# A change to a kernel

A Trainium2 kernel in raw Bass. Each change is traced through the code before it is run; then its result is given, and at the end why.

## The inputs

From the reference program:

~~~python
D_MODEL = 1024
BATCH = 1
SEQ = 128
DEPTH = 1
DEC_BATCH = 1
DEC_SEQ = 512
PAST_LEN = 256
GRID_W = 64
RET_HEADS = 4
RET_KD = D_MODEL // 8
RET_VD = D_MODEL // 4
RET_CHUNK = 128
DIFF_HEADS = 8
DIFF_HD = D_MODEL // 16
Q_BLOCK = 128
ROPE_BASE = 10000.0
N_GROUPS = 4
EXPERTS_PER_GROUP = 8
N_EXPERTS = N_GROUPS * EXPERTS_PER_GROUP
EXPERT_TOP_K = 2
EXPERT_FF = D_MODEL // 4
NORM_EPS = 1e-6
RET_QK_W = RET_HEADS * RET_KD
RET_V_W = RET_HEADS * RET_VD
DIFF_QK_W = DIFF_HEADS * 2 * DIFF_HD
DIFF_V_W = DIFF_HEADS * 2 * DIFF_HD
IN_WIDTHS = (RET_QK_W, RET_QK_W, RET_V_W, RET_V_W, DIFF_QK_W, DIFF_QK_W, DIFF_V_W, D_MODEL, D_MODEL)
IN_SPLITS = tuple(sum(IN_WIDTHS[:i + 1]) for i in range(len(IN_WIDTHS) - 1))
IN_W = sum(IN_WIDTHS)
kernel_name = 'hybrid_retention_diffattn_hmoe_diffusion_step'
F32 = jnp.float32
~~~

The reference program's inputs, by name, type and shape:

~~~text
x_prompt: float32 [1, 128, 1024]
x_sample: float32 [1, 512, 1024]
cache_diff_k: float32 [1, 1, 256, 8, 2, 64]
cache_diff_v: float32 [1, 1, 256, 8, 128]
state_ret_fwd: float32 [1, 1, 4, 128, 256]
state_ret_bwd: float32 [1, 1, 4, 128, 256]
c: float32 [1, 1024]
c_ctx: float32 [1024]
w_ada: float32 [1, 1024, 6144]
b_ada: float32 [1, 6144]
norm1_g: float32 [1, 1024]
norm2_g: float32 [1, 1024]
w_in: float32 [1, 1024, 8192]
ret_decay_fwd: float32 [1, 4]
ret_decay_bwd: float32 [1, 4]
ret_norm_g: float32 [1, 1024]
diff_lambda_q1: float32 [1, 64]
diff_lambda_k1: float32 [1, 64]
diff_lambda_q2: float32 [1, 64]
diff_lambda_k2: float32 [1, 64]
diff_subln_g: float32 [1, 128]
w_ret_o: float32 [1, 1024, 1024]
w_diff_o: float32 [1, 1024, 1024]
w_o: float32 [1, 1024, 1024]
router_group_w: float32 [1, 1024, 4]
router_group_b: float32 [1, 4]
router_expert_w: float32 [1, 1024, 32]
router_expert_b: float32 [1, 32]
moe_w_gate: float32 [1, 32, 1024, 256]
moe_w_up: float32 [1, 32, 1024, 256]
moe_w_down: float32 [1, 32, 256, 1024]
final_norm_g: float32 [1024]
~~~

## The kernel

This version passes the check below. Parts that the changes do not touch are left out, as marked.

~~~python
from contextlib import ExitStack
import numpy as np
import concourse.bass as bass
from concourse import mybir
F32 = mybir.dt.float32
F32R = mybir.dt.float32r
I32 = mybir.dt.int32
U32 = mybir.dt.uint32
ALU = mybir.AluOpType
ACT = mybir.ActivationFunctionType
AXX = mybir.AxisListType.X
P = 128
D = 1024
KC = D // P
NT = 5
PT = NT - 1
# ... lines 17 to 19 left out
AH, DH = 8, 64
CTX = 256
KEYS = 512 + CTX
GRP, EPG, NE, FF = 4, 8, 32, 256
BLK = 64
PAIRS = NE // 2
OVER = 20
SLOTS = (NE + OVER) * BLK
NPAIR = (NE + OVER) // 2
EPS = 1e-6
BIG = 1e30
def host_constants():
# ... lines 32 to 35 left out
    parts["ident"] = np.eye(P, dtype=np.float32)
# ... lines 37 to 49 left out
    parts = {k: parts[k] for k in ("rel_f", "rel_b", "on_f", "on_b", "pos_f", "pos_b", "ident", "kpos", "cos", "sin")}
# ... lines 51 to 56 left out
    r["before"] = (i[:, None] < i[None, :]) * 1.0
    r["ones"] = np.ones((P, P))
# ... lines 59 to 73 left out
def build(nc, a, o, coff, roff, nconst, nroute):
    ctx = ExitStack()
    with ctx:
# ... lines 77 to 85 left out
        arena = sb("arena", [P, 198 * KB])
# ... lines 87 to 93 left out
        setup_n = coff["ident"][0]
# ... lines 95 to 136 left out
        x1 = tiles(0, NT, D)
# ... lines 138 to 140 left out
        h2T = at(142, KC * NT * P).rearrange("p (k t) -> p k t", k=KC)
        scale2, shift2 = tiles(162, 2, D), tiles(170, 2, D)
        h2, square2 = tiles(130, 2, D), at(138, D)
        route = at(118, nroute)
        R = lambda k: route[:, roff[k][0]:roff[k][1]]
        rw = at(124, KC * 36).rearrange("p (k n) -> p k n", k=KC)
        rb = at(125.5, 36)
        n2_row = at(126, D)
# ... lines 149 to 157 left out
        fin_t = tiles(28, 2, D)
        scr_at = [178]
        def scratch(n):
            v = at(scr_at[0], n)
            scr_at[0] += -(-n // 8) / 32
            return v
        logits = scratch(NT * 36).rearrange("p (t n) -> p t n", t=NT)
        g_max, g_idx, g_sum, p_top = [scratch(NT) for _ in range(4)]
        g_eq, g_hot, g_diff = [scratch(NT * GRP).rearrange("p (t n) -> p t n", t=NT) for _ in range(3)]
        e_m, e_eq = [scratch(NT * NE).rearrange("p (t n) -> p t n", t=NT) for _ in range(2)]
        hot = scratch(2 * NT * NE).rearrange("p (k t n) -> p k t n", k=2, t=NT)
        e_max, e_idx = scratch(2 * NT).rearrange("p (k t) -> p k t", k=2), scratch(2 * NT).rearrange("p (k t) -> p k t", k=2)
        e_x, e_den = scratch(NT), scratch(NT)
# ... lines 171 to 177 stand in the diff
        cmp_p = scratch(2 * NT * (NPAIR - 1)).rearrange("p (x m) -> p x m", m=NPAIR - 1)
        hot_all = scratch(2 * NT * P)
        hot_pos = hot_all.rearrange("p (x n) -> p x n", n=P)
        low_p = hot_all[:, 0:NE * NE].rearrange("p (e f) -> p e f", e=NE)
        val_pair = scratch(2 * NT * NPAIR).rearrange("p (x n) -> p x n", n=NPAIR)
        ov_cmp = scratch(OVER * NE).rearrange("p (j e) -> p j e", j=OVER)
        ov_f, n_ov_f = scratch(OVER), scratch(1)
        assert scr_at[0] <= 198, scr_at[0]
        row_idx = sb("row_idx", [P, NPAIR], U32)
        idx_now = sb("idx_now", [P, 1], U32)
        y_idx = sb("y_idx", [P, 2 * NT], U32)
        w_tok = sb("w_tok", [P, 2, NT])
        ov_exp, n_ov = sb("ov_exp", [P, OVER], I32), sb("n_ov", [P, 1], I32)
        ssq, msq, rstd = sb("ssq", [P, NT]), sb("msq", [P, NT]), sb("rstd", [P, NT])
# ... lines 192 to 208 left out
        B = lambda i: ps[:, i, :]
        psf = ps[:].rearrange("p b n -> p (b n)")
        score = [psf[:, 2 * N512:2 * N512 + KEYS], psf[:, 2 * N512 + KEYS:2 * N512 + 2 * KEYS]]
        h2_dram = nc.dram_tensor("h2_rows", [NT * P, D], F32).ap()
# ... lines 213 to 219 left out
        WHOLE = ["wr0", "wr1", "wd0", "wd1", "wo0", "wo1"]
# ... lines 221 to 231 left out
        plan = []
        dense = []
        def put_dense(*item):
            plan.append(("dense", len(dense)))
            dense.append(item)
        def emit(item):
            if item[0] == "cv":
                plan.append(item)
            else:
                put_dense(*item)
        def unit(s, hh):
            out = []
            i = unit_at[(s, hh)]
            for t in range(NT):
                out.append(("mm", s, t, hh))
                if t == 2 and i + 1 < N_SPLIT:
                    out.append(("cv", i + 1))
# ... lines 249 to 251 left out
        plan.append(("cv", 0))
        for t in range(2):
            for half in range(2):
                put_dense("T4", "h", t, half)
        ada_k = [(r, k) for r in (1, 2) for k in range(KC)]
        n = 0
        for item in [x for s in ("rq", "rk", "rv0", "rv1") for x in section(s)]:
# ... lines 259 to 261 left out
            if item[1] == "rq" and item[3] == 0 and item[2] + 2 < NT:
                for half in range(2):
                    put_dense("T4", "h", item[2] + 2, half)
            n += 1
            if n % 2 == 0 and ada_k:
                plan.append(("ada",) + ada_k.pop(0))
# ... lines 268 to 282 left out
        for item in [x for s in ("dq0", "dk0", "dv0") for x in section(s)]:
            emit(item)
            if item[0] != "cv":
                if n % 2:
                    plan.extend(gaps.get(n // 2, []))
                n += 1
        plan.append(("ret_end",))
        for s, hh, half in (("rg0", 0, None), ("rg0", 1, None), ("rg1", 0, 0), ("rg1", 1, 1)):
            for item in unit(s, hh):
                emit(item)
                if half is not None and item[0] == "mm" and item[2]:
                    put_dense("T4", "o", item[2] - 1, half)
            if half is not None:
                put_dense("T4", "o", PT, half)
        def prep(h, i):
            put_dense("T4", "prep", h, i)
        steps = [(h, t) for h in range(AH) for t in range(NT)]
        def attention(half, work):
            for i in range(3):
                prep(4 * half, i)
            mine = [s for s in range(len(steps)) if steps[s][0] // 4 == half]
            extra = {4 * half + h: [(4 * half + h + 1, i) for i in range(3)] for h in range(3)}
            share = [work[len(work) * j // len(mine):len(work) * (j + 1) // len(mine)] for j in range(len(mine))]
            for j, s in enumerate(mine):
                h, t = steps[s]
                plan.append(("S", s))
# ... lines 309 to 312 left out
                plan.append(("AT", s))
                if j:
                    plan.append(("PV", s - 1))
            plan.append(("PV", mine[-1]))
        attention(0, [x for s in ("gr0", "gr1", "gd0", "gd1") for x in section(s)])
        for s in ["dq1", "dk1", "dv1"]:
            for item in section(s):
                emit(item)
        attention(1, [x for s in ("wr0", "wr1") for x in section(s)])
        plan.append(("att_end",))
        for s in ("wd0", "wd1"):
            for t in range(NT):
                if s == "wd0":
                    put_dense("T4", "od", t, 0)
                    put_dense("T4", "od", t, 1)
                put_dense("mm", s, t, None)
# ... lines 329 to 337 stand in the diff
            if kind == "T4":
                return "A" if what == "prep" or n % 2 == 0 else "D"
            return "D" if what[:2] in ("rg", "wr", "wd", "wo") else "A"
        count = {"A": 0, "D": 0}
        freed = []
        for n in range(len(dense)):
            e = final_engine(n)
            count[e] += 1
            freed.append((e, count[e]))
        rope_at = {}
        for item in dense:
            if item[0] == "mm" and item[1][:2] in ("dq", "dk") and item[2] < PT and item[3] == 1:
                rope_at[item[1:3]] = len(rope_at) + 1
        gate_at = {}
        for item in dense:
# ... lines 353 to 355 left out
        for item in dense:
# ... lines 357 to 359 left out
        unit_end = {n: unit_at[(item[1], item[3])] for n, item in enumerate(dense) if item[0] == "mm" and item[2] == PT}
# ... lines 361 to 366 left out
        for e in plan:
# ... lines 368 to 383 left out
        pe_dense, freed_a, freed_d = sem("pe_dense"), sem("freed_a"), sem("freed_d")
# ... lines 385 to 389 left out
        pe_scores, max_ready, exp_done, mixed_ready = sem("pe_scores"), sem("max_ready"), sem("exp_done"), sem("mixed_ready")
# ... lines 391 to 393 left out
        pe_at, at_read, pe_pv, pv_read = sem("pe_at"), sem("at_read"), sem("pe_pv"), sem("pv_read")
        od_scaled, x1_ready = sem("od_scaled"), sem("x1_ready")
        st_mod, st_ret, st_kv = sem("st_mod"), sem("st_ret"), [sem("st_kv0"), sem("st_kv1")]
        st_fill = sem("st_fill")
        st_h2 = [sem("st_h2_0"), sem("st_h2_1")]
        ld_x1, ld_g1, ld_route, ld_row2 = sem("ld_x1"), sem("ld_g1"), sem("ld_route"), sem("ld_row2")
        st_sq2, pool2, h2_ready, pe_h2, h2_read, pe_logits = (sem(x) for x in
            ("st_sq2", "pool2", "h2_ready", "pe_h2", "h2_read", "pe_logits"))
        route_d, route_a, pe_rank, pe_table, idx_ready = (sem(x) for x in
            ("route_d", "route_a", "pe_rank", "pe_table", "idx_ready"))
# ... lines 404 to 410 left out
        (ov_free, ov_idx, ov_x, ov_w, ov_xt, ov_xr, ov_gu, ov_tanh, ov_half, ov_act, ov_aT, ov_ar, ov_dn, ov_ya,
         ov_yd, ov_st, ov_over) = (sem("ov_" + x) for x in ("free", "idx", "x", "w", "xt", "xr", "gu", "tanh", "half",
                                   "act", "aT", "ar", "dn", "ya", "yd", "st", "over"))
# ... lines 414 to 418 left out
        def wait_freed(eng, n):
            e, v = freed[n]
            eng.wait_ge(freed_a if e == "A" else freed_d, v)
# ... lines 422 to 424 left out
        def _(sp):
# ... lines 426 to 474 left out
            def fill_out():
                for i in range(OVER * BLK // (NT * P)):
                    r0 = NE * BLK + i * NT * P
# ... lines 478 to 491 left out
            def gate_out(n):
                _, s, t, hh = dense[n]
                v = spill_at[dense[n][1:]]
# ... lines 495 to 505 left out
            def residual():
# ... lines 507 to 510 left out
                for t in range(NT):
                    src = a["x_prompt"][0] if t == PT else a["x_sample"][0][t * P:(t + 1) * P, :]
                    sp.dma_start(x1[:, t, :], src).then_inc(ld_x1, 16)
# ... lines 514 to 520 left out
            def load_expert(e, slot):
                load_gate_up(e, slot)
                load_down(e, slot)
            for e in plan:
                if e[0] == "ada":
                    i = e[1] * KC + e[2]
                    if i + 2 < 3 * KC:
                        load_ada(i + 2)
                    if i == 3 * KC - 1:
                        mod_out()
                elif e[0] == "U" and e[1] in (3, 4) and e[2] == 1:
                    state_out_dma(e[1] - 3)
                elif e[0] == "ret_end":
                    sp.wait_ge(pe_rt, NT)
# ... lines 535 to 540 stand in the diff
                elif e[0] == "att_end":
                    residual()
                    load_expert(0, 0)
                    load_expert(1, 1)
                elif e[0] == "dense":
                    n = e[1]
                    item = dense[n]
                    if item[1][:2] in ("gr", "gd"):
                        gate_out(n)
                    if n in unit_end:
                        i = unit_end[n]
                        if i + 2 < len(UNITS):
                            load_w(i + 2)
                        if item[1][:2] == "dk" and item[3] == 1:
# ... lines 555 to 562 left out
                        sp.wait_ge(pe_dense, n + 1)
                        load_gates(1, gd_t, ld_gd)
                    elif n == last_of["wd1"]:
                        sp.wait_ge(pe_dense, n + 1)
                        sp.dma_start(route, a["route"]).then_inc(ld_route, 16)
                        sp.dma_start(rw[:, :, 0:GRP], a["router_group_w"][0].rearrange("(k p) n -> p k n", p=P)).then_inc(ld_route, 16)
                        sp.dma_start(rw[:, :, GRP:36], a["router_expert_w"][0].rearrange("(k p) n -> p k n", p=P)).then_inc(ld_route, 16)
                        sp.dma_start(rb[:, 0:GRP], a["router_group_b"][0].partition_broadcast(P)).then_inc(ld_route, 16)
                        sp.dma_start(rb[:, GRP:36], a["router_expert_b"][0].partition_broadcast(P)).then_inc(ld_route, 16)
                        sp.dma_start(n2_row, a["norm2_g"][0].partition_broadcast(P)).then_inc(ld_route, 16)
                    elif item == ("T4", "m", PT, 1):
                        sp.wait_ge(pe_dense, n + 1)
                        for i in range(2):
                            sp.dma_start(scale2[:, i, :], mod_dram[i, 4 * D:5 * D].partition_broadcast(P)).then_inc(ld_row2, 16)
# ... lines 577 to 585 stand in the diff
            load_expert(3, 3)
            for i in range(2):
                sp.dma_start(g2_rows[:, i, :], mod_dram[i, 5 * D:6 * D].partition_broadcast(P)).then_inc(ld_fin, 16)
            sp.dma_start(fin_row, a["final_norm_g"].partition_broadcast(P)).then_inc(ld_fin, 16)
            def pair_io(p, par, load):
                if load:
                    sp.wait_ge(pe_gu, p + 1)
                    for i in range(2):
                        load_gate_up(2 * p + 4 + i, 2 * par + i)
                    sp.wait_ge(pe_dn, p + 1)
                    for i in range(2):
                        load_down(2 * p + 4 + i, 2 * par + i)
                sp.wait_ge(y_a, p + 1)
                sp.wait_ge(y_d, p + 1)
# ... lines 600 to 608 left out
            with sp.Fori(0, OVER // 2) as j:
                with sp.If(n_over > 2 * j):
                    sp.wait_ge(ov_free, j + 1)
                    for i in range(2):
                        e = sp.value_load(ov_exp[0:1, bass.ds(2 * j + i, 1)], min_val=0, max_val=NE - 1)
# ... lines 614 to 634 left out
        def _(pe):
            ident = C("ident")
            pe.wait_ge(ld_const, 32)
            pe.wait_ge(dve_set, 1)
            pe.transpose(B(7)[:, 0:41], rows[0:41, :], ident[0:41, 0:41]).then_inc(pe_set, 1)
# ... lines 640 to 650 left out
            def mod_columns(r):
# ... lines 652 to 654 left out
                for m in range(4):
                    mm = pe.transpose(B(2)[:, m * P:(m + 1) * P], mod_rows[:, r, m * P:(m + 1) * P], ident)
# ... lines 657 to 660 left out
            def dense_item(n):
                item = dense[n]
# ... lines 663 to 665 left out
                if item[0] == "mm":
                    _, s, t, hh = item
# ... lines 668 to 687 left out
                else:
                    _, what, t, half = item
# ... lines 690 to 717 left out
                    for k in range(4):
                        mm = pe.transpose(out[:, k * P:(k + 1) * P], src[k], ident)
                mm.then_inc(pe_dense, 1)
            def update(e):
                _, u, half, b = e
                dirn, t = UPDATES[u]
                ub, sc = order[e]
                pe.wait_ge(u_keys, u + 1)
                if ub:
                    pe.wait_ge(u_read, ub)
                if b == 4 and sc:
                    pe.wait_ge(sc_masked, sc)
                for i in range(2):
                    h = 2 * half + i
# ... lines 732 to 741 stand in the diff
                        mod_columns(e[1])
                elif e[0] == "U":
                    update(e)
                elif e[0] == "RT":
                    t = e[1]
                    if n_rt:
                        pe.wait_ge(rt_read, n_rt)
                    if n_rt == 0:
                        pe.wait_ge(mod_cols, 3)
                    for h in range(RH):
                        pe.transpose(B(2)[:, h * P:(h + 1) * P], rq[:, t, h * P:(h + 1) * P], ident)
                    for h in range(RH):
                        mm = pe.transpose(B(3)[:, h * P:(h + 1) * P], rk[:, t, h * P:(h + 1) * P], ident)
                    mm.then_inc(pe_rt, 1)
                    n_rt += 1
                elif e[0] == "SC":
# ... lines 758 to 762 left out
                    for h in range(RH):
                        mm = pe.matmul(B(4)[:, h * P:(h + 1) * P], rkT[:, h * P:(h + 1) * P], rqT[:, h * P:(h + 1) * P],
                                       start=(h == 0), stop=(h == RH - 1), skip_group_check=True)
                    mm.then_inc(pe_sc, 1)
                elif e[0] == "O":
# ... lines 768 to 776 left out
                    for h in range(RH):
                        out = B(5 + h // 2)[:, (h % 2) * RV:(h % 2 + 1) * RV]
                        mm = pe.matmul(out, sm[:, h * P:(h + 1) * P], rv[:, t, h * RV:(h + 1) * RV],
                                       start=(h % 2 == 0), stop=(t == PT and h % 2 == 1), skip_group_check=True)
                        if t != PT:
                            pe.matmul(out, qf[:, h * P:(h + 1) * P], state_f[:, h * RV:(h + 1) * RV],
                                      start=False, stop=False, skip_group_check=True)
                            mm = pe.matmul(out, qb[:, h * P:(h + 1) * P], states_b[:, t, h * RV:(h + 1) * RV],
                                           start=False, stop=(h % 2 == 1), skip_group_check=True)
                    mm.then_inc(pe_o, 1)
                elif e[0] == "S":
                    s = e[1]
                    h, t = steps[s]
# ... lines 790 to 797 left out
                    for c in range(2):
# ... lines 799 to 802 left out
                        for lo, hi in spans:
                            keys = kT[h % 2][:, lo:hi] if t < PT else kT[h % 2][:, KEYS:KEYS + P]
                            mm = pe.matmul(score[c][:, lo:hi], q, keys, start=True, stop=True, skip_group_check=True)
                    mm.then_inc(pe_scores, 1)
                elif e[0] == "AT":
                    s = e[1]
                    h, t = steps[s]
                    pe.wait_ge(mixed_ready, s + 1)
                    if s:
                        pe.wait_ge(at_read, s)
                    else:
                        pe.wait_ge(o_read, NT)
                    for k in range(6 if t < PT else 1):
                        mm = pe.transpose(B(5 + k // 4)[:, (k % 4) * P:(k % 4 + 1) * P], mixed[:, k * P:(k + 1) * P], ident)
                    mm.then_inc(pe_at, 1)
                elif e[0] == "PV":
                    s = e[1]
                    h, t = steps[s]
                    c0 = P * (h % 4)
                    pe.wait_ge(at_read, s + 1)
                    if s:
                        pe.wait_ge(pv_read, s)
                    else:
                        pe.wait_ge(u_read, 2 * len(UPDATES))
                    if t == 0:
                        wait_freed(pe, where[("mm", f"dv{h // 4}", PT)])
                    if t == PT:
                        mm = pe.matmul(B(7)[:, 0:P], mixedT[s % 2][:, 0:P], dv[:, PT, c0:c0 + P], start=True, stop=True)
                    else:
                        for k in range(6):
# ... lines 833 to 865 stand in the diff
            mm.then_inc(pe_table, 1)
            def gathered(slot):
                for k in range(KC):
                    mm = pe.transpose(B(k // 4)[:, (k % 4) * P:(k % 4 + 1) * P], xg[:, slot, k * P:(k + 1) * P], ident)
                return mm
            def gate_up(slot, e0, bank_at):
                for k in range(KC):
                    for i in range(2):
                        mm = pe.matmul(B(bank_at)[BLK * i:BLK * (i + 1), :], xgT[slot][:, k, BLK * i:BLK * (i + 1)],
                                       w_gu[e0 + i][:, k, :, :].rearrange("p g f -> p (g f)"), start=(k == 0), stop=(k == KC - 1))
                return mm
            def hidden(slot):
                for k in range(2):
                    mm = pe.transpose(B(4)[:, k * P:(k + 1) * P], act_a[:, slot, k * P:(k + 1) * P], ident)
# ... lines 880 to 935 left out
        def _(act):
            chain = [0]
            def link(ins):
                chain[0] += 1
                ins.then_inc(act_chain, 1)
                act.wait_ge(act_chain, chain[0])
            act.wait_ge(ld_small, 16 * 16)
            act.activation(rows_t[0:16, :], rows[0:16, :], ACT.Tanh, scale=0.5).then_inc(act_set, 1)
            for t in range(NT):
# ... lines 945 to 948 left out
                act.activation(square_t, xn[:, t, :], ACT.Square, accum_out=ssq[:, t:t + 1]).then_inc(ssq_ready, 1)
# ... lines 950 to 966 left out
            def dense_item(n):
                item = dense[n]
                src = B(n % 2)
                if item[0] == "T4":
                    if freed[n][0] != "A":
                        return
                    _, what, t, half = item
                    act.wait_ge(pe_dense, n + 1)
                    if what == "prep":
                        h, i = t, half
                        if i == 0:
                            if h < 2:
                                act.wait_ge(dve_set, 8)
                            act.copy(qz[h % 2][0:DH, 0, :], src[0:DH, :])
                            ins = act.copy(qz[h % 2][DH:P, 1, :], src[DH:P, :])
                        elif i == 1:
                            ins = act.copy(kT[h % 2][:, 0:512], src)
                        else:
                            act.copy(kT[h % 2][:, 512:KEYS + P], src[:, 0:3 * P])
                            act.copy(qzp[h % 2][0:DH, 0, :], src[0:DH, 3 * P:4 * P])
                            ins = act.copy(qzp[h % 2][DH:P, 1, :], src[DH:P, 3 * P:4 * P])
# ... lines 988 to 1009 left out
                _, s, t, hh = item
# ... lines 1011 to 1033 left out
                    if s[2] == "1" and t == PT:
                        act.wait_ge(st_kv[0], 16 * 2)
                if s == "dq0" and t == 0:
                    act.wait_ge(dve_set, 6)
                dst = {"rq": rq, "rk": rk, "rv": rv, "dq": dq, "dk": dk, "dv": dv}[kind]
                c0 = N256 * hh + (N512 * int(s[2]) if kind == "rv" else 0)
                free(act.copy(dst[:, t, c0:c0 + N256], src), n)
            def high_part(n):
                _, _, t, half = dense[n]
                wait_freed(act, n)
                act.copy(h_hi[:, 4 * half:4 * half + 4, t * P:(t + 1) * P],
                         h_full[:, 4 * half:4 * half + 4, t * P:(t + 1) * P]).then_inc(h_rounded, 1)
            for e in plan:
                if e[0] == "dense":
# ... lines 1048 to 1053 stand in the diff
                    act.copy(w_hi[i % 2][:], w_raw[i % 2]).then_inc(w_rounded, 1)
                elif e[0] == "RT":
                    i = RET.index(e[1])
                    act.wait_ge(pe_rt, i + 1)
                    if i == 0:
                        act.wait_ge(mod_cols, 3)
                        act.wait_ge(st_mod, 16 * 8)
                    else:
                        act.wait_ge(pe_sc, i)
                        if i > 1:
                            act.wait_ge(q_scaled, i - 1)
                    act.copy(rqT, B(2))
                    act.copy(rkT, B(3)).then_inc(rt_read, 1)
                elif e[0] == "O":
                    i = RET.index(e[1])
                    act.wait_ge(pe_o, i + 1)
                    act.copy(ret[:, e[1], 0:N512], B(5))
                    act.copy(ret[:, e[1], N512:D], B(6)).then_inc(o_read, 1)
                elif e[0] == "S":
                    s = e[1]
                    h, t = steps[s]
                    n = KEYS if t < PT else P
                    act.wait_ge(max_ready, s + 1)
                    if s:
                        act.wait_ge(mixed_ready, s)
                    for c in range(2):
                        act.activation(probs[:, c, 0:n], score[c][:, 0:n], ACT.Exp, bias=neg_mx[:, s % 2, c:c + 1],
                                       scale=DH ** -0.5, accum_out=den[:, s % 2, c:c + 1]).then_inc(exp_done, 1)
                elif e[0] == "AT":
                    s = e[1]
                    act.wait_ge(pe_at, s + 1)
                    if steps[s][1] < PT:
                        act.copy(mixedT[s % 2][:, 0:N512], B(5))
                        act.copy(mixedT[s % 2][:, N512:KEYS], B(6)[:, 0:CTX]).then_inc(at_read, 1)
                    else:
                        act.copy(mixedT[s % 2][:, 0:P], B(5)[:, 0:P]).then_inc(at_read, 1)
                elif e[0] == "PV":
                    s = e[1]
                    h, t = steps[s]
                    act.wait_ge(pe_pv, s + 1)
                    if s == 0:
                        act.wait_ge(pe_o, NT)
# ... lines 1096 to 1111 stand in the diff
            act.activation(e_x, e_x, ACT.Exp).then_inc(route_a, 1)
            def pair(p, par):
                act.wait_ge(pe_xt, p + 1)
                for i in range(2):
                    ins = act.copy(xgT[par][:, 4 * i:4 * i + 4, :], B(i).rearrange("p (k n) -> p k n", k=4))
                ins.then_inc(xt_read, 1)
            def pair_gate(p, par):
                act.wait_ge(pe_gu, p + 1)
                act.activation(act_t[:, par, :], B(2 + par)[:, 0:FF], ACT.Tanh, scale=0.5).then_inc(gu_tanh, 1)
            def pair_hidden(p, par):
                act.wait_ge(pe_aT, p + 1)
                act.copy(act_aT[par], B(4)[:, 0:2 * P].rearrange("p (k n) -> p k n", k=2)).then_inc(aT_read, 1)
            def pair_rows(p, par, turn, first=False):
                act.wait_ge(pe_dn, p + 1)
                if not first:
                    act.wait_ge(st_y[par], 16 * turn)
                act.copy(y_out[:, par, 0:N512], B(5)).then_inc(y_a, 1)
# ... lines 1129 to 1146 left out
            with act.Fori(0, OVER // 2) as j:
                with act.If(n_over > 2 * j):
                    act.wait_ge(ov_xt, j + 1)
                    for i in range(2):
                        ins = act.copy(xgT[0][:, 4 * i:4 * i + 4, :], B(i).rearrange("p (k n) -> p k n", k=4))
# ... lines 1152 to 1155 left out
                    act.copy(act_aT[0], B(4)[:, 0:2 * P].rearrange("p (k n) -> p k n", k=2)).then_inc(ov_ar, 1)
                    act.wait_ge(ov_dn, j + 1)
                    act.copy(y_out[:, 0, 0:N512], B(5)).then_inc(ov_ya, 1)
                with act.Else():
                    act.nop()
            for t in range(NT):
                act.wait_ge(y_used, t + 1)
                act.activation(y1[:, t % 2, :], x1[:, t, :], ACT.Square, accum_out=ssq[:, t:t + 1]).then_inc(fin_sq, 1)
        @block.vector
        def _(dve):
            chain = [0]
            def link(ins):
                chain[0] += 1
                ins.then_inc(dve_chain, 1)
                dve.wait_ge(dve_chain, chain[0])
# ... lines 1171 to 1197 left out
            for t in range(NT):
                dve.tensor_scalar(xn[:, t, :], xn[:, t, :], rstd[:, t:t + 1], None, ALU.mult).then_inc(xn_ready, 1)
# ... lines 1200 to 1220 left out
            def dense_item(n):
                item = dense[n]
                src = B(n % 2)
                if item[0] == "T4":
                    if freed[n][0] != "D":
                        return
                    _, what, t, half = item
# ... lines 1228 to 1247 left out
                _, s, t, hh = item
# ... lines 1249 to 1292 left out
                elif kind == "wo":
                    dve.wait_ge(pe_dense, n + 1)
                    dve.wait_ge(ld_x1, 16 * NT)
                    dve.wait_ge(ld_g1, 32)
                    m = merge_t[:, n % 2, :]
                    if n_out[0]:
                        dve.wait_ge(x1_ready, n_out[0])
                    n_out[0] += 1
                    free(dve.tensor_tensor(m, src, g1_rows[:, 1 if t == PT else 0, c0:c0 + N512], ALU.mult), n)
                    wait_freed(dve, n)
                    dve.tensor_tensor(x1[:, t, c0:c0 + N512], x1[:, t, c0:c0 + N512], m, ALU.add).then_inc(x1_ready, 1)
            def low_part(n):
                _, _, t, half = dense[n]
# ... lines 1306 to 1317 stand in the diff
                    dve.tensor_tensor(w_lo[i % 2][:], w_raw[i % 2], w_hi[i % 2][:].bitcast(F32), ALU.subtract).then_inc(w_split, 1)
                elif e[0] == "ada":
                    if e[2] == KC - 1:
                        ada_rows_out(e[1])
                elif e[0] == "U":
                    _, u, half, b = e
                    dirn, t = UPDATES[u]
                    n_read += 1
                    dve.wait_ge(pe_u, n_read)
                    if n_read == 1:
                        dve.wait_ge(ld_state, 32)
                    if t == PT:
                        i = 0 if dirn == "f" else 1
# ... lines 1331 to 1378 left out
                elif e[0] == "S":
                    s = e[1]
                    h, t = steps[s]
# ... lines 1382 to 1384 left out
                    link(dve.tensor_reduce(mx[:, 1:2], score[1][:, 0:n], AXX, ALU.max))
                    dve.tensor_scalar(neg_mx[:, s % 2, :], mx[:], -DH ** -0.5, None, ALU.mult).then_inc(max_ready, 1)
                    dve.wait_ge(exp_done, 2 * s + 2)
                    if s >= 2:
                        dve.wait_ge(pv_read, s - 1)
                    link(dve.reciprocal(rden[:, s % 2, :], den[:, s % 2, :]))
                    link(dve.scalar_tensor_tensor(out=coef[:, s % 2:s % 2 + 1], in0=rden[:, s % 2, 1:2], scalar=neg_lam[:],
                                                  in1=den[:, s % 2, 0:1], op0=ALU.mult, op1=ALU.mult))
                    if s:
                        dve.wait_ge(pe_at, s)
                    if t < PT:
                        dve.scalar_tensor_tensor(out=mixed, in0=probs[:, 1, :], scalar=coef[:, s % 2:s % 2 + 1],
                                                 in1=probs[:, 0, :], op0=ALU.mult, op1=ALU.add).then_inc(mixed_ready, 1)
# ... lines 1398 to 1417 stand in the diff
                return ap.unsqueeze(2).to_broadcast([P, ap.shape[1], n])
# ... lines 1419 to 1425 stand in the diff
            link(dve.tensor_reduce(g_max, lgrp, AXX, ALU.max))
            dve.tensor_tensor(g_diff, lgrp, over_last(g_max, GRP), ALU.subtract).then_inc(route_d, 1)
            def first_hit(eq, values, top, idx, onehot, ramp_n):
                n = ramp_n
                rr = R("ramp32")[:, 0:n].unsqueeze(1).to_broadcast([P, NT, n])
                link(dve.tensor_tensor(eq, values, over_last(top, n), ALU.is_equal))
                link(dve.scalar_tensor_tensor(out=eq, in0=eq, scalar=-100.0, in1=rr, op0=ALU.mult, op1=ALU.add))
                link(dve.tensor_reduce(idx, eq, AXX, ALU.min))
                link(dve.tensor_scalar(idx, idx, 100.0, None, ALU.add))
                link(dve.tensor_tensor(onehot, rr, over_last(idx, n), ALU.is_equal))
            first_hit(g_eq, lgrp, g_max, g_idx, g_hot, GRP)
            link(dve.tensor_scalar(g_hot, g_hot, BIG, BIG, ALU.mult, ALU.subtract))
            link(dve.tensor_tensor(e_m.rearrange("p t (g e) -> p t g e", g=GRP), logits[:, :, GRP:36].rearrange("p t (g e) -> p t g e", g=GRP),
                                   g_hot.unsqueeze(3).to_broadcast([P, NT, GRP, EPG]), ALU.add))
            for k in range(2):
                link(dve.tensor_reduce(e_max[:, k, :], e_m, AXX, ALU.max))
                first_hit(e_eq, e_m, e_max[:, k, :], e_idx[:, k, :], hot[:, k, :, :], NE)
                if k == 0:
                    link(dve.scalar_tensor_tensor(out=e_m, in0=hot[:, 0, :, :], scalar=-2 * BIG, in1=e_m, op0=ALU.mult, op1=ALU.add))
            dve.tensor_tensor(e_x, e_max[:, 1, :], e_max[:, 0, :], ALU.subtract).then_inc(route_d, 1)
            dve.tensor_tensor(e_any, hot[:, 0, :, :], hot[:, 1, :, :], ALU.add).then_inc(route_d, 1)
            dve.wait_ge(route_a, 2)
            link(dve.tensor_reduce(g_sum, g_diff, AXX, ALU.add))
            link(dve.tensor_scalar(e_den, e_x, 1.0, None, ALU.add))
# ... lines 1450 to 1458 stand in the diff
            link(dve.tensor_reduce(over_at, low_p, AXX, ALU.add))
            link(dve.tensor_tensor(over_end, over_at, over, ALU.add))
            def pick(dst, table):
                for k in range(2):
                    ins = dve.tensor_tensor(prod[:, k, :, :], hot[:, k, :, :], table, ALU.mult)
                link(ins)
                link(dve.tensor_reduce(dst.rearrange("p (k t) -> p k t", k=2), prod, AXX, ALU.add))
            pick(rk_s, rank_m)
            pick(ob_s, over_at.unsqueeze(1).to_broadcast([P, NT, NE]))
            link(dve.tensor_tensor(cmp_r, over_last(rk_s, 9), ramp("x64", 2 * NT), ALU.is_ge))
            link(dve.tensor_reduce(qq, cmp_r, AXX, ALU.add))
            link(dve.tensor_scalar(has, qq, 1.0, None, ALU.min))
            ei = e_idx.rearrange("p k t -> p (k t)")
            link(dve.tensor_tensor(ob_s, ob_s, qq, ALU.add))
            link(dve.tensor_tensor(ob_s, ob_s, ei, ALU.subtract))
            link(dve.scalar_tensor_tensor(out=ob_s, in0=ob_s, scalar=NE - 1.0, in1=has, op0=ALU.add, op1=ALU.mult))
# ... lines 1475 to 1483 left out
            for k in range(2):
                ins = dve.tensor_tensor(val_pair[:, k * NT:(k + 1) * NT, :], val_pair[:, k * NT:(k + 1) * NT, :],
                                        over_last(R("token"), NPAIR), ALU.mult)
            ins.then_inc(route_d, 1)
            link(dve.tensor_tensor(ov_cmp, ramp_row(over_end, OVER), over_last(R("ramp20"), NE), ALU.is_le))
            link(dve.tensor_reduce(ov_f, ov_cmp, AXX, ALU.add))
            link(dve.tensor_scalar(ov_f, ov_f, NE - 1.0, None, ALU.min))
            link(dve.tensor_copy(ov_exp[:], ov_f))
            link(dve.tensor_copy(n_ov[:], over_end[:, NE - 1:NE]))
# ... lines 1493 to 1528 left out
            def last(t):
# ... lines 1530 to 1532 left out
                dve.scalar_tensor_tensor(out=fin_t[:, t % 2, :], in0=x1[:, t, :], scalar=rstd[:, t:t + 1], in1=fin_row,
                                         op0=ALU.mult, op1=ALU.mult).then_inc(fin_ready, 1)
            dve.wait_ge(ld_fin, 16 * 3)
            for t in range(NT):
# ... lines 1537 to 1542 left out
                dve.tensor_tensor(x1[:, t, :], x1[:, t, :], acc, ALU.add).then_inc(y_used, 1)
# ... lines 1544 to 1548 left out
        def _(pool):
            chain = [0]
            def link(ins):
                chain[0] += 1
                ins.then_inc(pool_chain, 1)
                pool.wait_ge(pool_chain, chain[0])
            pool.wait_ge(ssq_ready, NT)
            link(pool.tensor_scalar(msq[:], ssq[:], 1.0 / D, EPS, ALU.mult, ALU.add))
            pool.wait_ge(dve_set, 1)
            pool.tensor_tensor(rstd[:], msq[:], neg_half[:, 0:NT], ALU.pow).then_inc(rstd_ready, 1)
# ... lines 1559 to 1571 left out
            for e in plan:
# ... lines 1573 to 1591 left out
                elif e[0] == "att_end":
                    pool.wait_ge(pv_read, len(steps))
# ... lines 1594 to 1599 left out
            def inverse_root(t, done):
                link(pool.tensor_scalar(msq[:, t:t + 1], ssq[:, t:t + 1], 1.0 / D, EPS, ALU.mult, ALU.add))
                pool.tensor_tensor(rstd[:, t:t + 1], msq[:, t:t + 1], neg_half[:, 0:1], ALU.pow).then_inc(done, 1)
            for t in range(NT):
                pool.wait_ge(st_sq2, t + 1)
                inverse_root(t, pool2)
            pool.wait_ge(idx_ready, 1)
            pool.wait_ge(st_h2[0], 16 * 3)
            pool.wait_ge(st_h2[1], 16 * 2)
            for p in range(PAIRS):
                if p >= 2:
                    pool.wait_ge(pe_xt, p - 1)
                pool.indirect_dma_start(xg[:, p % 2, :], None, h2_dram, bass.IndirectOffsetOnAxis(ap=row_idx[:, p:p + 1], axis=0)).then_inc(ld_xg[p % 2], 16)
# ... lines 1613 to 1615 left out
            with pool.Fori(0, OVER // 2) as j:
                with pool.If(n_over > 2 * j):
                    pool.wait_ge(ov_idx, j + 1)
                    pool.sem_inc(ov_take, 1)
                    pool.indirect_dma_start(xg[:, 0, :], None, h2_dram, bass.IndirectOffsetOnAxis(ap=idx_now[:], axis=0)).then_inc(ov_x, 16)
# ... lines 1621 to 1641 left out
def kernel(**inputs):
# ... lines 1643 to 1652 left out
    return tuple(r.results[0][n] for n, _ in _OUTS)
~~~

## The check

Each version is built for the chip and then run in the instruction-level simulator with its race detector on. The run must end, and the outputs must be finite and agree with the reference within bounds. A version can fail by a data race, a semaphore race, a deadlock, NaN or inf, wrong values, a read of memory that it has not written, or a refusal by the build. The simulator fills memory that was never written with NaN and refuses most reads of bytes that still belong to an earlier tile. The race detector takes semaphore waits and drains, with what follows from them, as order. Queue order serves between TensorE's matmuls and transposes, except in the row-tile case below; on another engine it does not order a compute instruction's write after an earlier compute instruction's read, whatever the distance. It also counts as data races, when nothing orders them, two engines on one PSUM bank and 32-partition quadrant, reads included; two matmuls from different row tiles of one tiling mode into one bank and quadrant; and two Pool instructions in which different Q7 cores both read or both write the same 16 partitions, the cores being counted from each operand's start partition. A wait on an engine's compute instruction covers its earlier compute instructions. Most reads of SBUF or PSUM bytes last written under another tensor's name are refused, padding included.

## Change 1, to the kernel above

~~~diff
--- before.py
+++ after.py
@@ -171,7 +171,7 @@
         e_any = scratch(NT * NE).rearrange("p (t n) -> p t n", t=NT)
         rank_m = scratch(NT * NE).rearrange("p (t n) -> p t n", t=NT)
         prod = scratch(2 * NT * NE).rearrange("p (k t n) -> p k t n", k=2, t=NT)
-        cnt, over, over_at, over_end = [scratch(NE) for _ in range(4)]
+        cnt_a, cnt_b, over, over_at, over_end = [scratch(NE) for _ in range(5)]
         cmp9 = scratch(NE * 9).rearrange("p (e m) -> p e m", m=9)
         cmp_r = scratch(2 * NT * 9).rearrange("p (x m) -> p x m", m=9)
         rk_s, ob_s, qq, slot, pair_i, pos_i, has = [scratch(2 * NT) for _ in range(7)]
@@ -329,9 +329,15 @@
         for t in range(NT):
             put_dense("T4", "m", t, 0)
             put_dense("T4", "m", t, 1)
-        for s in ("wo0", "wo1"):
-            for t in range(NT):
-                put_dense("mm", s, t, None)
+        put_dense("mm", "wo0", 0, None)
+        for t in range(NT):
+            if t + 1 < NT:
+                put_dense("mm", "wo0", t + 1, None)
+            put_dense("mm", "wo1", t, None)
+            plan.append(("N", t))
+            if t:
+                plan.append(("R", t - 1))
+        plan.append(("R", NT - 1))
         where = {(item[:3] if item[0] == "mm" else item): n for n, item in enumerate(dense)}
         def final_engine(n):
             kind, what = dense[n][0], dense[n][1]
@@ -535,6 +541,10 @@
                     sp.wait_ge(u_keys, len(UPDATES))
                     load_ctx(0)
                     fill_out()
+                elif e[0] == "N":
+                    t = e[1]
+                    sp.wait_ge(h2_ready, t + 1)
+                    sp.dma_start(h2_dram[t * P:(t + 1) * P, :], h2[:, t % 2, :]).then_inc(st_h2[t % 2], 16)
                 elif e == ("PV", 19):
                     sp.wait_ge(pe_pv, 20)
                     load_ctx(1)
@@ -577,9 +587,6 @@
                             sp.dma_start(shift2[:, i, :], mod_dram[i, 3 * D:4 * D].partition_broadcast(P)).then_inc(ld_row2, 16)
             sp.wait_ge(pe_dense, last_of["wo1"] + 1)
             load_expert(2, 2)
-            for t in range(NT):
-                sp.wait_ge(h2_ready, t + 1)
-                sp.dma_start(h2_dram[t * P:(t + 1) * P, :], h2[:, t % 2, :]).then_inc(st_h2[t % 2], 16)
             sp.wait_ge(idx_ready, 1)
             sp.wait_ge(st_h2[0], 16 * 3)
             sp.wait_ge(st_h2[1], 16 * 2)
@@ -732,10 +739,29 @@
                     mm = pe.matmul(B(b)[:, i * RV:(i + 1) * RV], ks[:, u % 2, h * P:(h + 1) * P],
                                    rv[:, t, h * RV:(h + 1) * RV], start=(i == 0), stop=(i == 1), skip_group_check=True)
                 mm.then_inc(pe_u, 1)
+            def logits_of(t):
+                pe.wait_ge(h2_ready, t + 1)
+                if t:
+                    pe.wait_ge(h2_read, t)
+                else:
+                    pe.wait_ge(at_read, len(steps))
+                for k in range(KC):
+                    mm = pe.transpose(B(5 + k // 4)[:, (k % 4) * P:(k % 4 + 1) * P], h2[:, t % 2, k * P:(k + 1) * P], ident)
+                mm.then_inc(pe_h2, 1)
+                if t == 0:
+                    pe.wait_ge(ld_route, 16 * 6)
+                    pe.wait_ge(mixed_ready, len(steps))
+                pe.wait_ge(h2_read, t + 1)
+                for k in range(KC):
+                    mm = pe.matmul(B(2)[:, t * 36:(t + 1) * 36], h2T[:, k, t * P:(t + 1) * P], rw[:, k, :],
+                                   start=(k == 0), stop=(k == KC - 1), skip_group_check=True)
+                mm.then_inc(pe_logits, 1)
             n_rt = n_sc = n_o = 0
             for e in plan:
                 if e[0] == "dense":
                     dense_item(e[1])
+                elif e[0] == "R":
+                    logits_of(e[1])
                 elif e[0] == "ada":
                     ada(e[1], e[2])
                     if e[2] == KC - 1:
@@ -833,33 +859,9 @@
                             v = dv[:, k, c0:c0 + P] if k < 4 else ctx_v[:, k - 4, c0:c0 + P]
                             mm = pe.matmul(B(7)[:, 0:P], mixedT[s % 2][:, k * P:(k + 1) * P], v, start=(k == 0), stop=(k == 5))
                     mm.then_inc(pe_pv, 1)
-            for t in range(NT):
-                pe.wait_ge(h2_ready, t + 1)
-                if t == 0:
-                    wait_freed(pe, len(dense) - 1)
-                    wait_freed(pe, len(dense) - 2)
-                else:
-                    pe.wait_ge(h2_read, t)
-                for k in range(KC):
-                    mm = pe.transpose(B(k // 4)[:, (k % 4) * P:(k % 4 + 1) * P], h2[:, t % 2, k * P:(k + 1) * P], ident)
-                mm.then_inc(pe_h2, 1)
-                if t == 0:
-                    pe.wait_ge(ld_route, 16 * 6)
-                pe.wait_ge(h2_read, t + 1)
-                if t == 0:
-                    pe.wait_ge(mixed_ready, len(steps))
-                for k in range(KC):
-                    mm = pe.matmul(B(2)[:, t * 36:(t + 1) * 36], h2T[:, k, t * P:(t + 1) * P], rw[:, k, :],
-                                   start=(k == 0), stop=(k == KC - 1), skip_group_check=True)
-            mm.then_inc(pe_logits, 1)
             pe.wait_ge(route_d, 3)
-            for t in range(NT):
-                for u in range(t + 1):
-                    pe.matmul(B(3)[:, t * NE:(t + 1) * NE], R("before") if u == t else R("ones"), e_any[:, u, :],
-                              start=(u == 0), stop=(u == t), skip_group_check=True)
-            for u in range(NT):
-                mm = pe.matmul(B(4)[:, 0:NE], R("ones"), e_any[:, u, :], start=(u == 0), stop=(u == NT - 1))
-            mm.then_inc(pe_rank, 1)
+            pe.matmul(B(3)[:, 0:NT * NE], R("before"), e_any.rearrange("p t n -> p (t n)"), start=True, stop=True)
+            pe.matmul(B(4)[:, 0:NT * NE], R("ones"), e_any.rearrange("p t n -> p (t n)"), start=True, stop=True).then_inc(pe_rank, 1)
             pe.wait_ge(route_d, 4)
             for x in range(2 * NT):
                 mm = pe.matmul(B(5)[:, 0:NPAIR], hot_pos[:, x, :], val_pair[:, x, :], start=(x == 0), stop=(x == 2 * NT - 1))
@@ -1048,6 +1050,18 @@
                     dense_item(e[1])
                     if dense[e[1]][:2] == ("T4", "h"):
                         high_part(e[1])
+                elif e[0] == "N":
+                    t = e[1]
+                    act.wait_ge(x1_ready, 2 * t + 2)
+                    if t:
+                        act.wait_ge(st_sq2, t)
+                    act.activation(square2, x1[:, t, :], ACT.Square, accum_out=ssq[:, t:t + 1]).then_inc(st_sq2, 1)
+                elif e[0] == "R":
+                    t = e[1]
+                    act.wait_ge(pe_h2, t + 1)
+                    for i in range(2):
+                        ins = act.copy(h2T[:, 4 * i:4 * i + 4, t * P:(t + 1) * P], B(5 + i).rearrange("p (k n) -> p k n", k=4))
+                    ins.then_inc(h2_read, 1)
                 elif e[0] == "cv":
                     i = e[1]
                     act.wait_ge(ld_w[i % 2], 16 * (i // 2 + 1))
@@ -1096,16 +1110,6 @@
                     scale_copy(od[:, t, h * P:(h + 1) * P], B(7)[:, 0:P], rden[:, s % 2, 0:1])
                     act.activation(B(7)[:, P:2 * P], B(7)[:, 0:P], ACT.Square, scale=rden[:, s % 2, 0:1],
                                    accum_out=od_ss[:, t, h:h + 1]).then_inc(pv_read, 1)
-            for t in range(NT):
-                act.wait_ge(x1_ready, NT + t + 1)
-                if t:
-                    act.wait_ge(st_sq2, t)
-                act.activation(square2, x1[:, t, :], ACT.Square, accum_out=ssq[:, t:t + 1]).then_inc(st_sq2, 1)
-            for t in range(NT):
-                act.wait_ge(pe_h2, t + 1)
-                for i in range(2):
-                    ins = act.copy(h2T[:, 4 * i:4 * i + 4, t * P:(t + 1) * P], B(i).rearrange("p (k n) -> p k n", k=4))
-                ins.then_inc(h2_read, 1)
             act.wait_ge(route_d, 1)
             act.activation(g_diff, g_diff, ACT.Exp).then_inc(route_a, 1)
             act.wait_ge(route_d, 2)
@@ -1306,12 +1310,30 @@
                 dve.wait_ge(h_rounded, 2 * t + half + 1)
                 at_ = (slice(None), slice(4 * half, 4 * half + 4), slice(t * P, (t + 1) * P))
                 dve.tensor_tensor(h_lo[at_], h_full[at_], h_hi[at_].bitcast(F32), ALU.subtract).then_inc(h_split, 1)
+            def router_input(t):
+                if t == 0:
+                    dve.wait_ge(ld_route, 16 * 6)
+                    dve.wait_ge(ld_row2, 16 * 4)
+                    for i in range(2):
+                        ins = dve.scalar_tensor_tensor(out=scale2[:, i, :], in0=scale2[:, i, :], scalar=1.0, in1=n2_row,
+                                                       op0=ALU.add, op1=ALU.mult)
+                    link(ins)
+                i = 1 if t == PT else 0
+                dve.wait_ge(pool2, t + 1)
+                if t >= 2:
+                    dve.wait_ge(pe_h2, t - 1)
+                    dve.wait_ge(st_h2[t % 2], 16 * (t // 2))
+                link(dve.scalar_tensor_tensor(out=h2[:, t % 2, :], in0=x1[:, t, :], scalar=rstd[:, t:t + 1], in1=scale2[:, i, :],
+                                              op0=ALU.mult, op1=ALU.mult))
+                dve.tensor_tensor(h2[:, t % 2, :], h2[:, t % 2, :], shift2[:, i, :], ALU.add).then_inc(h2_ready, 1)
             n_read = 0
             for e in plan:
                 if e[0] == "dense":
                     dense_item(e[1])
                     if dense[e[1]][:2] == ("T4", "h"):
                         low_part(e[1])
+                elif e[0] == "N":
+                    router_input(e[1])
                 elif e[0] == "cv":
                     i = e[1]
                     dve.wait_ge(w_rounded, i + 1)
@@ -1398,20 +1420,6 @@
                     else:
                         dve.scalar_tensor_tensor(out=mixed[:, 0:P], in0=probs[:, 1, 0:P], scalar=coef[:, s % 2:s % 2 + 1],
                                                  in1=probs[:, 0, 0:P], op0=ALU.mult, op1=ALU.add).then_inc(mixed_ready, 1)
-            dve.wait_ge(ld_route, 16 * 6)
-            dve.wait_ge(ld_row2, 16 * 4)
-            for i in range(2):
-                ins = dve.scalar_tensor_tensor(out=scale2[:, i, :], in0=scale2[:, i, :], scalar=1.0, in1=n2_row, op0=ALU.add, op1=ALU.mult)
-            link(ins)
-            for t in range(NT):
-                i = 1 if t == PT else 0
-                dve.wait_ge(pool2, t + 1)
-                if t >= 2:
-                    dve.wait_ge(pe_h2, t - 1)
-                    dve.wait_ge(st_h2[t % 2], 16 * (t // 2))
-                link(dve.scalar_tensor_tensor(out=h2[:, t % 2, :], in0=x1[:, t, :], scalar=rstd[:, t:t + 1], in1=scale2[:, i, :],
-                                              op0=ALU.mult, op1=ALU.mult))
-                dve.tensor_tensor(h2[:, t % 2, :], h2[:, t % 2, :], shift2[:, i, :], ALU.add).then_inc(h2_ready, 1)
             def ramp_row(ap, lead=NE):
                 return ap.unsqueeze(1).to_broadcast([P, lead, ap.shape[1]])
             def over_last(ap, n):
@@ -1419,7 +1427,7 @@
             def ramp(name, lead):
                 r = R(name)
                 return r.unsqueeze(1).to_broadcast([P, lead, r.shape[1]])
-            dve.wait_ge(pe_logits, 1)
+            dve.wait_ge(pe_logits, NT)
             link(dve.tensor_tensor(logits, B(2)[:, 0:NT * 36].rearrange("p (t n) -> p t n", t=NT),
                                    rb.unsqueeze(1).to_broadcast([P, NT, 36]), ALU.add))
             lgrp = logits[:, :, 0:GRP]
@@ -1450,9 +1458,14 @@
             link(dve.tensor_tensor(e_den, e_den, g_sum, ALU.mult))
             link(dve.reciprocal(w_tok[:, 0, :], e_den))
             link(dve.tensor_tensor(w_tok[:, 1, :], w_tok[:, 0, :], e_x, ALU.mult))
+            cnt, cnt_next = cnt_a, cnt_b
             dve.wait_ge(pe_rank, 1)
             link(dve.tensor_copy(rank_m.rearrange("p t n -> p (t n)"), B(3)[:, 0:NT * NE]))
             link(dve.tensor_copy(cnt, B(4)[:, 0:NE]))
+            for t in range(1, NT):
+                dve.tensor_tensor(rank_m[:, t, :], rank_m[:, t, :], cnt, ALU.add)
+                link(dve.tensor_tensor(cnt_next, cnt, B(4)[:, t * NE:(t + 1) * NE], ALU.add))
+                cnt, cnt_next = cnt_next, cnt
             link(dve.tensor_tensor(cmp9, over_last(cnt, 9), ramp("x64", NE), ALU.is_gt))
             link(dve.tensor_reduce(over, cmp9, AXX, ALU.add))
             link(dve.tensor_tensor(low_p, ramp_row(over), R("lower").rearrange("p (e f) -> p e f", e=NE), ALU.mult))
~~~

### Trace

1. Hunks, in order.
 - Scratch: `cnt` becomes `cnt_a, cnt_b`, which adds 32 floats.
 - Plan: wo0 and wo1 are interleaved by tile, with new `N` and `R` entries.
 - SP: the h2 stores move into `N`.
 - PE: `logits_of(t)` transposes into banks 5 and 6 instead of 0 and 1, writes logits into bank 2, and increments `pe_logits` once per tile.
 - PE: two wide rank matmuls go into banks 3 and 4.
 - ACT: the Square moves into `N`, with threshold `2 * t + 2` on `x1_ready`. The h2T copies move into `R`.
 - DVE: `router_input` moves into `N`, `pe_logits` is awaited to NT, and a prefix sum over `rank_m` and `cnt` is added.

2. Does the scratch still fit? In units of 1/32 KiB (8 floats):
 - logits 23, the g group 4+9, e_m and e_eq 40, hot 40, e_max and e_idx 4, e_x and e_den 2: total 122.
 - e_any 20, rank_m 20, prod 40: 202.
 - Five counts, 20: 222.
 - cmp9 36, cmp_r 12, seven vectors 14: 284.
 - cmp_p 32, hot_all 160, val_pair 33, ov_cmp 80, ov_f 3, n_ov_f 1: 593.

 593 units are 18976 bytes. The start is 178 KiB = 182272 bytes, so the end is 201248 against 198 KiB = 202752. The assert holds with 1504 bytes to spare.

3. The plan order, run by hand. First `put_dense("mm", "wo0", 0, None)`. Then:
 - t=0: wo0/1, wo1/0, N0.
 - t=1: wo0/2, wo1/1, N1, R0.
 - t=2: wo0/3, wo1/2, N2, R1.
 - t=3: wo0/4, wo1/3, N3, R2.
 - t=4: wo1/4, N4, R3, and after the loop R4.

 wo0 runs one tile ahead of wo1 until the last trip.

4. What does `x1_ready` count? `final_engine` sends "wo" to D, and the DVE branch ends each such item with `dve.tensor_tensor(x1[:, t, c0:c0 + N512], ... ALU.add).then_inc(x1_ready, 1)`. One increment per item gives wo0/0 → 1, wo0/1 → 2, wo1/0 → 3, wo0/2 → 4, wo1/1 → 5, wo0/3 → 6, wo1/2 → 7, wo0/4 → 8, wo1/3 → 9, wo1/4 → 10. So tile t is complete at 2t+3 for t = 0 to 3, and at 10 for t = 4.

5. What does ACT wait for? `act.wait_ge(x1_ready, 2 * t + 2)` gives 2, 4, 6, 8, 10. Only the last equals the needed value. At t=0 the value 2 means wo0/0 and wo0/1 have finished; wo1/0 may not have begun its add into tile 0. At t=2 the value 6 is reached by wo0/3, before wo1/2 is added. The removed `NT + t + 1` was exact for the old order.

6. Does another line order that Square after the wo1 add? ACT's only other wait in `N` is `st_sq2 >= t`, its own earlier Square. ACT frees no wo item, and the printed ACT code has no further wait there. On the writer's side, wo1/0 waits on `pe_dense`, `ld_x1`, `ld_g1`, `x1_ready` 2 and its own `wait_freed`; none is incremented by the Square. The Square reads the whole of `x1[:, t, :]`, while the add writes 512 columns of it. The assignment of `c0` stands in a left-out line, but any such slice lies inside the row being read. The engines run independently unless a semaphore joins them, as the Trainium skill's big-picture page states. Read and write are unordered for t = 0 to 3.

7. Could a later wait hide it? `router_input(0)` on DVE waits `pool2 >= 1`, which follows the Square, but it stands after wo1/0 in DVE's stream. It orders later DVE work after the Square, not the wo1/0 add before or after it. The conflict stays open.

8. Is there a cycle that would stop the run earlier? DVE's N0 needs pool2, pool needs `st_sq2`, and ACT's N0 needs `x1_ready` 2, already issued. PE's R0 follows wo1/1 and needs h2_ready 1, then h2_read 1. ACT reaches R0 after N1, which needs count 4 from wo0/2; PE issued that before R0. DVE's N2 needs `pe_h2` 1 and `st_h2[0]` 16, which PE's R0 and SP's N0 supply. The last trip, R4 after R3, is fed by N4. No cycle appears in the printed lines.

9. Banks. R uses 5 and 6, last read by ACT's `AT` copies; `at_read >= len(steps)` covers those at t=0, and `h2_read >= t` covers reuse. Logits in bank 2 wait on `mixed_ready` for all steps, so the scores are no longer read. A later tile's start clears only bits, and the earlier tile's group of eight is already finished; its data stays. DVE reads bank 2 after `pe_logits >= 5`. The removed `wait_freed` pair guarded banks 0 and 1, and R no longer touches those.

10. Rank arithmetic. Each matmul is 128 by 160 columns, inside one bank. `rank_m[:, t]` gains the totals of tiles before t, since `cnt` is the running sum. Four swaps return `cnt` to `cnt_a`, holding all five totals. Each trip's link covers the unlinked rank add before it, so the next overwrite of `cnt_next` is ordered.

11. h2 at 130 to 138 KiB and h2T at 142 to 162 KiB are now written while wo matmuls remain. Which buffers the wo operands occupy stands in left-out lines, so nothing is concluded there.

12. Weighing. Space, deadlock, banks and rank values close on printed lines. The `x1_ready` thresholds are one short for four tiles, leaving ACT's Square and DVE's wo1 add on the same SBUF bytes without order. The missing edge exists on every schedule, and it would be met at N0, before any wrong value reaches an output. The forecast is a data race.

Verdict before the run: it fails with a data race (chance of passing: 4 in 100).

### Result

The version failed with a data race.

~~~text
RaceCondition: Single-core race (core 0)
WRITE(arena) without proper synchronization with prior op READ(arena) which is Activation instruction #592, but this WRITE is only synchronized with Activation instructions through #591.
Prior Instruction I-8042 : ACT Activation wait:S[x1_ready]>=2 out=[dt.float32@arena_set+35328:[[50688, 128], [1, 1024]], dt.float32@ssq_set:[[5, 128], [1, 1]]] in=[dt.float32@arena_set:[[50688, 128], [1, 1024]], 0, 1, 0] func=ActivationFunctionType.Square  update:S[st_sq2]++1
Current Instruction I-9428 : DVE TensorTensor wait:S[freed_d]>=60 out=[dt.float32@arena_set+512:[[50688, 128], [1, 512]]] in=[dt.float32@arena_set+512:[[50688, 128], [1, 512]], dt.float32@arena_set+19456:[[50688, 128], [1, 512]]] op=AluOpType.add  update:S[x1_ready]++1
~~~

## Trying a fix

Steps 4 to 6 found it. ACT I-8042, with `S[x1_ready]>=2`, is N0's Square; DVE I-9428, waiting `S[freed_d]>=60`, adds wo1/0 into columns 512 to 1023 of tile 0. The wait must count 3, 5, 7, 9, 10.

~~~diff
--- before.py
+++ after.py
@@ -1053,5 +1053,5 @@
                 elif e[0] == "N":
                     t = e[1]
-                    act.wait_ge(x1_ready, 2 * t + 2)
+                    act.wait_ge(x1_ready, min(2 * t + 3, 2 * NT))
                     if t:
                         act.wait_ge(st_sq2, t)
~~~

Each Square now waits for its own tile's wo1 add. Each awaited add precedes DVE's N entry for that tile, and its matmul precedes PE's R for the previous tile, so no cycle arises; the `min` keeps the last wait at the 10 available. No space or semaphore is added. The main risk is the one of step 11: h2 or h2T may overlap wo operands named in left-out lines, which the first race would have hidden. Chance of passing: 77 in 100.

The patched version passed the check.

The pass confirms the cause, and that no fault in the order or layout of h2, h2T and the wo operands showed in the check; the patched version was not run on a chip. The patch cures the fault without excess order: each Square waits exactly for its tile's second add. It gives up only the unsafe early start.

## Why change 1 failed

Where nothing else orders the reader after the tile's last writer, its count wait has to reach that writer's increment in the order of issue; this follows from the code and the check. The old `NT + t + 1` was exact while all wo0 items preceded wo1. On a chip too, the Trainium skill's big-picture page says that engines synchronise only through semaphores, so the sum of squares could take half a tile before its add, giving a wrong `rstd`.

The trace in hindsight. The forecast of a data race was right. Step 5 decided it, by setting the awaited counts against those of step 4; step 6 found no other order. Step 6's slice `c0` rested on a left-out line, and the message settles it: the write lies within the read row and covers 512 columns. Step 8 traced the cycle question with the failing thresholds; the patched version, with the higher ones, ran to its end. That pass agrees with step 9 (banks 5, 6 and 2) and step 10 (rank sums). Step 11's doubt about h2 and h2T beside the wo operands rested on left-out lines; the same pass closes it for the check.

To carry over. When a change reorders the producers behind a counted semaphore, write out the new order and recompute, for every consumer index including the last, which count covers that tile's final write.
